# A change to a kernel

A Trainium2 kernel in Tile. Each change is traced through the code before it is run; then its result is given, and at the end why.

## The reference

~~~python
import jax, jax.numpy as jnp
from jax import lax
import numpy as np
D_MODEL = 1024
BATCH = 1
SEQ = 2048
DEPTH = 1
D_MIX = D_MODEL
D_A = D_MIX // 2
D_B = D_MIX - D_A
CHUNK = 128
H_A = 4
HD_A = D_A // H_A
H_B = 4
HD_B = D_B // H_B
CONV_W = 31
D_FF = 4 * D_MODEL
IN_COLS = 2 * D_A + 2 * D_B
EPS = 1e-6
kernel_name = "hybrid_sgu_conformer_conv_block"
def rms_norm(x, g):
    xf = x.astype(jnp.float32)
    y = xf * lax.rsqrt(jnp.mean(xf * xf, axis=-1, keepdims=True) + EPS)
    return (y * g.astype(jnp.float32)).astype(x.dtype)
def layer_norm(x, g, b):
    xf = x.astype(jnp.float32)
    mu = jnp.mean(xf, axis=-1, keepdims=True)
    var = jnp.mean(jnp.square(xf - mu), axis=-1, keepdims=True)
    y = (xf - mu) * lax.rsqrt(var + EPS)
    return (y * g.astype(jnp.float32) + b.astype(jnp.float32)).astype(x.dtype)
def spatial_gating(u_a, v_a, ln_g, ln_b, w_s, b_s):
    bsz, seq, _ = u_a.shape
    u = jax.nn.gelu(u_a, approximate=False)
    v = layer_norm(jax.nn.gelu(v_a, approximate=False), ln_g, ln_b)
    v = v.reshape(bsz, seq // CHUNK, CHUNK, H_A, HD_A)
    mask = jnp.tril(jnp.ones((CHUNK, CHUNK), dtype=w_s.dtype))
    w = w_s * mask[None]
    mixed = jnp.einsum('hts,bcshd->bcthd', w, v)
    mixed = mixed + jnp.transpose(b_s)[None, None, :, :, None]
    return u * mixed.reshape(bsz, seq, D_A)
def conformer_conv(val_b, gate_b, conv_w, conv_b, ln_g, ln_b):
    bsz, seq, _ = val_b.shape
    g = val_b * jax.nn.sigmoid(gate_b)
    c = lax.conv_general_dilated(
        g, conv_w[:, None, :].astype(g.dtype),
        window_strides=(1,), padding=[(CONV_W - 1, 0)],
        dimension_numbers=('NWC', 'WIO', 'NWC'),
        feature_group_count=D_B)
    c = c + conv_b
    c = layer_norm(c.reshape(bsz, seq, H_B, HD_B),
                   ln_g.reshape(H_B, HD_B), ln_b.reshape(H_B, HD_B))
    return jax.nn.silu(c).reshape(bsz, seq, D_B)
def setup_inputs(seed: int = 0) -> dict:
    key = jax.random.key(seed)
    ks = jax.random.split(key, 20)
    f32 = jnp.float32
    nrm = lambda k, shape, scale: jax.random.normal(k, shape, f32) * scale
    return {
        "x": jax.random.normal(ks[0], (BATCH, SEQ, D_MODEL), f32),
        "norm1_g": 1.0 + nrm(ks[1], (DEPTH, D_MODEL), 0.05),
        "w_in": nrm(ks[2], (DEPTH, D_MODEL, IN_COLS), D_MODEL ** -0.5),
        "sgu_ln_g": 1.0 + nrm(ks[3], (DEPTH, D_A), 0.05),
        "sgu_ln_b": nrm(ks[4], (DEPTH, D_A), 0.02),
        "sgu_w": nrm(ks[5], (DEPTH, H_A, CHUNK, CHUNK), CHUNK ** -0.5),
        "sgu_b": 1.0 + nrm(ks[6], (DEPTH, H_A, CHUNK), 0.1),
        "conv_w": nrm(ks[7], (DEPTH, CONV_W, D_B), CONV_W ** -0.5),
        "conv_b": nrm(ks[8], (DEPTH, D_B), 0.02),
        "conv_ln_g": 1.0 + nrm(ks[9], (DEPTH, D_B), 0.05),
        "conv_ln_b": nrm(ks[10], (DEPTH, D_B), 0.02),
        "w_out": nrm(ks[11], (DEPTH, D_MIX, D_MODEL), D_MIX ** -0.5),
        "norm2_g": 1.0 + nrm(ks[12], (DEPTH, D_MODEL), 0.05),
        "w_ff1": nrm(ks[13], (DEPTH, D_MODEL, D_FF), D_MODEL ** -0.5),
        "w_ff2": nrm(ks[14], (DEPTH, D_FF, D_MODEL), D_FF ** -0.5),
        "final_g": 1.0 + nrm(ks[15], (D_MODEL,), 0.05),
    }
def reference(x, norm1_g, w_in, sgu_ln_g, sgu_ln_b, sgu_w, sgu_b, conv_w, conv_b,
              conv_ln_g, conv_ln_b, w_out, norm2_g, w_ff1, w_ff2, final_g):
    for l in range(DEPTH):
        h = rms_norm(x, norm1_g[l])
        proj = jnp.einsum('bsd,dc->bsc', h, w_in[l])
        u_a = proj[..., :D_A]
        v_a = proj[..., D_A:2 * D_A]
        val_b = proj[..., 2 * D_A:2 * D_A + D_B]
        gate_b = proj[..., 2 * D_A + D_B:]
        a_out = spatial_gating(u_a, v_a, sgu_ln_g[l], sgu_ln_b[l], sgu_w[l], sgu_b[l])
        b_out = conformer_conv(val_b, gate_b, conv_w[l], conv_b[l],
                               conv_ln_g[l], conv_ln_b[l])
        mix = jnp.concatenate([a_out, b_out], axis=-1)
        x = x + jnp.einsum('bsc,cd->bsd', mix, w_out[l])
        h = rms_norm(x, norm2_g[l])
        f = jnp.square(jax.nn.relu(jnp.einsum('bsd,df->bsf', h, w_ff1[l])))
        x = x + jnp.einsum('bsf,fd->bsd', f, w_ff2[l])
    return rms_norm(x, final_g)
_drawn_inputs = setup_inputs
def setup_inputs(seed=0):
    import zlib
    import numpy as np
    out = dict(_drawn_inputs(seed))
    spreads = {}
    factors = {'sgu_ln_g': 4.247,
     'sgu_ln_b': 24.792,
     'conv_b': 4.045,
     'conv_ln_b': 7.055,
     'conv_ln_g': 3.636,
     'sgu_b': 2.922}
    for name, (base, spread) in spreads.items():
        noise = np.random.default_rng([zlib.crc32(name.encode()), seed]).standard_normal(out[name].shape)
        drawn = base * np.exp(spread * noise) if base else spread * noise
        out[name] = __import__('jax').numpy.asarray(drawn.astype(out[name].dtype))
    for name, factor in factors.items():
        out[name] = (out[name] * factor).astype(out[name].dtype)
    return out
~~~

## The kernel

This version passes the check below. Parts that the changes do not touch are left out, as marked.

~~~python
from contextlib import ExitStack
from itertools import chain
import concourse.bass as bass
import concourse.tile as tile
from concourse import mybir
from concourse.masks import make_identity
from concourse._compat import with_exitstack
F32 = mybir.dt.float32
F32R = mybir.dt.float32r
BF16 = mybir.dt.bfloat16
AF = mybir.ActivationFunctionType
ALU = mybir.AluOpType
P = 128
D = 1024
S = 2048
NB = 4
TB = 512
KD = D // P
# ... lines 19 to 21 left out
EPS = 1e-6
V_G1, V_G2, V_LNG, V_LNB, V_CB, V_CG, V_CBE = 0, 8, 16, 20, 24, 28, 32
V_FG = 36
V_CW = 44
NV = V_CW + 4 * TAPS
SLOTS = 42
G_SLOTS = 7
# ... lines 29 to 37 stand in the diff
class Clocked:
    def __init__(self, engine, cost, clock=None):
        self.engine, self.cost, self.clock = engine, cost, clock or Clock()
    @property
    def time(self):
        return self.clock.time
    @time.setter
    def time(self, t):
        self.clock.time = t
# ... lines 47 to 56 left out
def hybrid_block_kernel(
# ... lines 58 to 62 left out
    w_v: bass.AP,
    w_o: bass.AP,
    w_1: bass.AP,
    w_2: bass.AP,
    sgu_wt: bass.AP,
    sgu_b: bass.AP,
    vecs: bass.AP,
# ... lines 70 to 80 stand in the diff
    def pool(stack, name, bufs, psum=False):
        return stack.enter_context(tc.tile_pool(
            name=name, bufs=bufs, reuse_waits="tile",
            space=bass.MemoryType.PSUM if psum else bass.MemoryType.SB))
    slots = pool(ctx, "slots", SLOTS)
    gpool = pool(ctx, "gpool", G_SLOTS)
    t2 = pool(ctx, "t2", T_SLOTS)
    wsum = pool(ctx, "wsum", 6)
    banks = {}
    early = ctx.enter_context(ExitStack())
    banks["mm"] = pool(early, "ps_mm", 5, True)
    banks["cv"] = pool(early, "ps_cv", 1, True)
    banks["tp"] = pool(early, "ps_tp", 2, True)
    p_d = dram.tile([2, 4, P, 2, TB], F32, name="p_d")
# ... lines 95 to 100 stand in the diff
        return slots.tile([P, 2, 512], F32R, tag="s", name=name)
    def tmp(name, dtype=F32):
        return t2.tile([P, 512], dtype, tag="tmp", name=name)
    def bank(kind, name):
        return banks[kind].tile([P, 512], F32, tag=kind, name=name)
    def mm_tile(name):
        return bank("mm", name)
    def tp_tile(name):
        return bank("tp", name)
    def tiny(name, n=4):
        return small.tile([P, n], F32, tag=f"{name}{n}", name=name)
    def act_pair(name):
        return slot(f"{name}_hi", F32R), slot(f"{name}_lo", F32R)
    def split(src, hi, lo):
        nc.scalar.copy(hi, src)
        rest(src, hi, lo)
    def rest(src, hi, lo):
# ... lines 118 to 124 stand in the diff
        split(src, o[:, 0, :], o[:, 1, :])
        return o
    def halves(pair):
        return [(pair[0][:, a * 512:a * 512 + 512], pair[1][:, a * 512:a * 512 + 512])
                for a in range(2)]
    def mm3(ps, lhs, rhs, start, stop):
        (lh, ll), (rh, rl) = lhs, rhs
        for n, (a, b) in enumerate(((lh, rh), (lh, rl), (ll, rh))):
            pe.matmul(ps, a, b, start=start and n == 0, stop=stop and n == 2,
                      skip_group_check=True)
    def blk(hl, k):
        sl = slice(k * P, k * P + P)
        return hl[0][:, sl], hl[1][:, sl]
# ... lines 138 to 146 left out
    raws, loaded = [], []
    taken = [0]
    def load_w(n):
        while len(raws) < min(n, len(stream)):
            raw = slot("raw")
            nc.sync.dma_start(raw, stream[len(raws)])
            raws.append(raw)
# ... lines 154 to 160 left out
    def next_w(ahead=AHEAD):
        prefetch(taken[0] + 1 + ahead)
        taken[0] += 1
        return loaded[taken[0] - 1]
# ... lines 165 to 174 left out
    def v(off, j):
        return vec[:, off + j:off + j + 1]
    def rsqrt(dst, src, mul):
        n = dst.shape[1]
        ve = tiny("ve")
        dve.tensor_scalar(ve[:, :n], src, mul, EPS, op0=ALU.mult, op1=ALU.add)
        nc.gpsimd.tensor_tensor(dst, ve[:, :n], nhalf.to_broadcast([P, n]), op=ALU.pow)
    def centre(mv, rs):
        rsqrt(rs, mv[:, :, 1], 1.0)
        nb = tiny("nb")
        dve.scalar_tensor_tensor(nb, mv[:, :, 0], -1.0, rs, op0=ALU.mult, op1=ALU.mult)
        return nb
    waiting, chains, tails = [], [], []
    def conv_chain(j, g, dst):
        acc = bank("cv", "acc")
        c = None
        for k in range(TAPS):
# ... lines 192 to 202 stand in the diff
    def conv_tail(j, c, dst):
        pt = tp_tile("ct")
        st = small.tile([P, 4, 6], F32, tag="st", name="st")
        mv = small.tile([P, 4, 2], F32, tag="mv", name="mv")
        rs = tiny("rs")
        for i in range(4):
            pe4.transpose(pt[:, i * P:(i + 1) * P], c[:, i * P:(i + 1) * P], ident)
        for i in range(4):
            dve.bn_stats(st[:, i, :], pt[:, i * P:(i + 1) * P])
# ... lines 212 to 215 left out
        for i in range(4):
            nc.scalar.activation(
                c[:, i * P:(i + 1) * P], pt[:, i * P:(i + 1) * P], AF.Identity,
                scale=rs[:, i:i + 1], bias=nb[:, i:i + 1])
# ... lines 220 to 224 left out
        nc.scalar.activation(y, pb, AF.Silu, scale=v(V_CG, j), bias=v(V_CBE, j))
        dst.done(4 + j)
        yield None
    def background():
# ... lines 229 to 233 left out
        while dve.time < pe.time - SLACK:
            while len(chains) < 1 and waiting:
                chains.append(waiting.pop(0))
# ... lines 237 to 242 left out
    class Parts:
# ... lines 244 to 257 left out
        def done(self, k):
# ... lines 259 to 261 left out
        def reload(self):
            for p in range(4):
                while not {2 * p, 2 * p + 1} <= self.ready:
                    yield
                self.claim(p)
                nc.sync.dma_start(
                    self.pairs[p].rearrange("p (a t) -> p a t", a=2), p_d[self.b - 2, p])
                yield
    h = [[] for _ in range(NB)]
    parts = [Parts(b) for b in range(NB)]
    mix = [[] for _ in range(NB)]
    xr = [[] for _ in range(NB)]
    acc = [[] for _ in range(NB)]
    xt1 = [[] for _ in range(NB)]
    r2 = [const.tile([P, 4], F32, name=f"r2_{b}") for b in range(NB)]
    queue = []
    def tick(n=2):
        while n and queue:
            if next(queue[0], 0) == 0:
                queue.pop(0)
# ... lines 282 to 287 stand in the diff
                queue.pop(0)
            elif waiting or chains or tails:
                pe.time += 0.1
                background()
    def norm1(b, r):
        ss = tiny("ss")
        xin = []
        def load(i):
            xin.append(slot("xin"))
            nc.sync.dma_start(xin[i], x[(4 * b + i) * P:(4 * b + i + 1) * P, :])
# ... lines 298 to 302 left out
            junk = t2.tile([P, 1024], BF16, tag="tmp", name="junk")
            nc.scalar.activation(junk, xin[i], AF.Square, accum_out=ss[:, i:i + 1])
        rsqrt(r, ss, 1.0 / D)
    def spread(r, ps):
        dg = tmp("dg")
        n = r.shape[1]
        dsb.tensor_tensor(
            dg.rearrange("p (n t) -> p n t", t=P)[:, :n, :],
            ident.unsqueeze(1).to_broadcast([P, n, P]),
            r.unsqueeze(2).to_broadcast([P, n, P]), op=ALU.mult)
        yield
        pe4.matmul(ps, ones, dg[:, :n * P], start=True, stop=True)
    def make_h(b, h):
# ... lines 316 to 318 left out
        ps = tp_tile("rbc")
        yield from spread(r, ps)
        hf = []
        def load(k):
            hf.append(tmp("hf"))
            nc.sync.dma_start(hf[k], xt[b, k // 2, :, k % 2, :])
# ... lines 325 to 335 left out
    def split_mix(src, mix):
        pair = None
        for k in range(KD):
            if k % 2 == 0:
                pair = halves(act_pair("m"))
            while k not in src.ready:
                yield
            split(src.at[k], *pair[k % 2])
            mix.append(pair[k % 2])
            yield
    def load_resid(b, kp):
        t = slot("xr")
        nc.sync.dma_start(t, xt[b, kp].rearrange("p a t -> p (a t)"))
        xt1[b].append(t)
        xr[b] += [t[:, 0:512], t[:, 512:1024]]
    def load_resids(b):
        for kp in range(4):
            load_resid(b, kp)
            yield
    def square_add(acc, src, last=False):
        sq = tmp("sq")[:, :src.shape[1]]
        nc.scalar.activation(sq, src, AF.Square)
        if not acc or last:
            acc.append(sq)
        else:
            gps.tensor_tensor(acc[0], acc[0], sq, op=ALU.add)
    def feature_sums(acc, n):
        pc = tp_tile("ssum")
        for i in range(n):
            for k, sq in enumerate(acc):
# ... lines 366 to 374 stand in the diff
        for k in range(KD):
            mm3(ps, blk(w, k), h[k], k == 0, k == KD - 1)
        return ps
    halo = [None] * 4
    def stage_g(b, h, dst, late, r_rows=None):
        if b < 2:
            dst.claim(2, 3)
        for j in range(4):
            pg = columns(h, "pg")
            sg = tmp("sg")
            if r_rows is None:
                nc.scalar.activation(sg, pg, AF.Sigmoid)
            else:
                dve.tensor_tensor(sg, pg, r_rows, op=ALU.mult)
                nc.scalar.activation(sg, sg, AF.Sigmoid)
# ... lines 390 to 396 stand in the diff
                nc.gpsimd.memset(g[:, :HALO], 0.0)
            else:
                nc.gpsimd.tensor_copy(g[:, :HALO], halo[j])
            dve.tensor_tensor(g[:, HALO:], pv, sg, op=ALU.mult)
            if b < NB - 1:
# ... lines 402 to 408 stand in the diff
            w = halves(next_w())
            for i in range(4):
# ... lines 411 to 417 stand in the diff
        for i in range(4):
            gv.append(tmp("gv"))
            nc.scalar.activation(
                gv[i], ps[i], AF.Gelu, scale=1.0 if r is None else r[:, i:i + 1])
            st = small.tile([P, 6], F32, tag="vst", name="vst")
            dve.bn_stats(st, gv[i])
            dve.bn_aggr(mv[:, i, :], st)
        nb = centre(mv, rs)
        r_rows = None
        if r is not None:
            pr = tp_tile("rbc")
            for _ in spread(r, pr):
                pass
            r_rows = slot("r_rows")[:, :512]
# ... lines 432 to 444 left out
        late = []
        for j in range(4):
            pu = columns(h, "pu")
            u = dst.place(j, "u")
            if r_rows is not None:
                dve.tensor_tensor(u, pu, r_rows, op=ALU.mult)
            nc.scalar.activation(u, pu if r_rows is None else u, AF.Gelu)
            if j == 0:
                for i in range(4):
                    nc.scalar.activation(
                        gv[i], gv[i], AF.Identity, scale=rs[:, i:i + 1], bias=nb[:, i:i + 1])
# ... lines 456 to 479 stand in the diff
        xk.append(slot("xk"))
        nc.sync.dma_start(xk[kp], xt[0, kp].rearrange("p a t -> p (a t)"))
    r0 = tiny("r1")
    stats = norm1(0, r0)
    next(stats)
    nc.sync.dma_start(wt, sgu_wt.rearrange("h s t -> s h t"))
# ... lines 486 to 489 left out
    for kp in range(4):
        prefetch(kp + 1)
        for a, hl in enumerate(halves(act_pair("h"))):
            xa = xk[kp][:, a * 512:a * 512 + 512]
            g1 = v(V_G1, 2 * kp + a)
            nc.scalar.activation(hl[0], xa, AF.Copy, scale=g1)
            dve.scalar_tensor_tensor(
                hl[1], xa, g1, hl[0].bitcast(F32), op0=ALU.mult, op1=ALU.subtract)
            h[0].append(hl)
    queue.append(stats)
    def make_cbias():
        for j in range(4):
            ps = tp_tile("rowsum")
            pe4.matmul(ps[:, :P], ones, wt[:, j, :], start=True, stop=True)
# ... lines 504 to 516 stand in the diff
    queue.append(split_mix(parts[0], mix[0]))
    queue.append(load_resids(0))
# ... lines 519 to 525 stand in the diff
    queue.append(load_resids(1))
    stage_g(3, h[3], parts[3], late)
    drain()
    BANK = {1: ("y", True), 2: ("x", True), 5: ("z", True), 6: ("y", False), 7: ("y", False),
            3: ("z", False), 4: ("y", False)}
    INTO = {1: (0, 0), 2: (0, 0), 5: (1, 1), 6: (0, 1), 7: (1, 1), 3: (0, 1), 4: (1, 0)}
    class Pipe:
        def __init__(self, items, name, post=None):
            self.items, self.name, self.post = list(items), name, post
            self.at, self.src, self.ops = [0] * 5, {}, {}
        def run(self, *upto):
            for s, n in zip(range(4, -1, -1), upto):
                while self.at[s] < min(n, len(self.items)):
                    self.one(s)
        def one(self, s):
            if s and self.at[s - 1] <= self.at[s]:
                self.one(s - 1)
            self.step(s, self.at[s])
            self.at[s] += 1
        def step(self, s, n):
# ... lines 546 to 551 stand in the diff
                self.ops[key] = slot2(self.name)
                nc.scalar.copy(self.ops[key][:, 0, :], self.src[key])
            elif s == 3:
                o = self.ops[key]
                rest(self.src.pop(key), o[:, 0, :], o[:, 1, :])
            elif self.post:
                self.post(key, self.ops.pop(key))
        def upto(self, n):
            for s in range(5):
                while self.at[s] < min(n, len(self.items)):
                    self.one(s)
        def get(self, key):
            n = next(n for n in range(len(self.items)) if self.items[n][0] == key)
            self.upto(n + 1)
            return self.ops.pop(key, None)
    def order_of(units):
        return ORDER if len(units) == 1 else ORDER2
    def left(src, units, tag):
        raw, sums = {}, {}
        def loader(m):
            def load():
                raw[m] = [slot("wraw"), slot("wraw")]
                for a in range(2):
                    nc.sync.dma_start(raw[m][a], src[m, a])
            return load
        def maker(m, i):
            def make():
                (r11, r12), (r21, r22) = [(t[:, :512], t[:, 512:]) for t in raw[m]]
                if i in (5, 6):
                    sums[m, i] = wsum.tile([P, 512], F32, tag="ws", name="ws")
# ... lines 582 to 588 stand in the diff
                dsb.tensor_tensor(out, x, y, op=op)
                return out
            return make
# ... lines 592 to 597 stand in the diff
            dsb.tensor_tensor(out, x, y, op=ALU.subtract)
        if i == 5:
            sub(b11, b12, b11)
        elif i == 6:
            sub(b11, b22, b11)
        elif i == 7:
            sub(b12, b22, b12)
# ... lines 605 to 775 stand in the diff
            fr[i] = slot("fraw")
            nc.sync.dma_start(fr[i], f_d[pair][n, i].rearrange("p m t -> p (m t)"))
        b = [[fr[0], fr[1]], [fr[2], fr[3]]]
        for i in DOWN:
            w2[i] = []
            for m in range(2):
                if pair == 0:
                    w2st.get(("w2", 2 * n + m, i))
                w2[i].append(slot2("w2o"))
# ... lines 785 to 789 left out
    gens = chain(*[f_ops(n // 8, n % 8, fops[n], w2s[n]) for n in range(16)])
    def finish(b, acc):
        for _ in range(4):
            yield
        r = tiny("r1")
        rsqrt(r, feature_sums(acc, 4), 1.0 / D)
        yield
        ps = tp_tile("rbc3")
        yield from spread(r, ps)
        x = dn["x"][b]
        for k in range(KD):
            yield
            dve.scalar_tensor_tensor(x[k], x[k], v(V_FG, k), ps, op0=ALU.mult, op1=ALU.mult)
            if k % 2:
                for a in range(2):
                    nc.sync.dma_start(out[b, k // 2, :, a, :], x[k - 1 + a])
    def down_chunk(pair, n, after):
        ops, w2 = fops[8 * pair + n], w2s[8 * pair + n]
        bks = {}
        accs = down_accs[pair]
        done = [0, 0]
        for i, j in STEPS:
            bank_, first = BANK[i]
            a, t = INTO[i]
            if first:
                bks[bank_, j] = mm_tile("py")
            ps = bks[bank_, j]
            for m in range(2):
                hl = [o[:, m * 512:m * 512 + 512] for o in ops[i]]
# ... lines 819 to 822 left out
            if n == 7 and LAST[a, t] == i:
                done[t] += 1
                square_add(accs[t], x, done[t] == 8)
                if done[t] == 8:
                    queue.append(finish(2 * pair + t, accs[t]))
            if j == 3:
                after(n, i)
                beside(2)
            elif j == 1:
                beside(0)
# ... lines 833 to 850 stand in the diff
            if n == 7 and pair == 0:
                for k in range(8):
                    if k * 7 // 8 == DOWN.index(i):
                        load_x1(2 + k % 2, k // 2)
        return after
    for pair in range(2):
        for n in range(8):
            down_chunk(pair, n, after_down(pair))
    drain()
_INS = ["x", "xt", "w_ct", "w_v", "w_o", "w_1", "w_2", "sgu_wt", "sgu_b", "vecs"]
def kernel(x, norm1_g, w_in, sgu_ln_g, sgu_ln_b, sgu_w, sgu_b, conv_w, conv_b,
# ... lines 862 to 869 left out
    w1, w2 = np.asarray(w_ff1)[0], np.asarray(w_ff2)[0]
# ... lines 871 to 890 left out
    for name in _INS:
        a = arrays[name]
        ins[f"in_{name}"] = a
        args.append(nc.dram_tensor(f"in_{name}", a.shape, mybir.dt.from_np(a.dtype), kind="ExternalInput").ap())
# ... lines 895 to 900 left out
~~~

## The check

Each version is built for the chip and then run in the instruction-level simulator with its race detector on. The run must end, and the outputs must be finite and agree with the reference within bounds. A version can fail by a data race, a semaphore race, a deadlock, NaN or inf, wrong values, a read of memory that it has not written, or a refusal by the build. The simulator fills memory that was never written with NaN and refuses most reads of bytes that still belong to an earlier tile. Tile gives a tile its slot at its first write; tiles of one tag take their slots in the order in which the code first writes them, while other ready work may be reordered; a deadlock over slots is found when the kernel is built. The race detector takes semaphore waits and drains, with what follows from them, as order. Queue order serves between TensorE's matmuls and transposes, except in the row-tile case below; on another engine it does not order a compute instruction's write after an earlier compute instruction's read, whatever the distance. It also counts as data races, when nothing orders them, two engines on one PSUM bank and 32-partition quadrant, reads included; two matmuls from different row tiles of one tiling mode into one bank and quadrant; and two Pool instructions in which different Q7 cores both read or both write the same 16 partitions, the cores being counted from each operand's start partition. A wait on an engine's compute instruction covers its earlier compute instructions. Most reads of SBUF or PSUM bytes last written under another tensor's name are refused, padding included.

## Change 1, to the kernel above

~~~diff
--- before.py
+++ after.py
@@ -29,9 +29,11 @@
 T_SLOTS = 10
 AHEAD = 3
 LAG = 1.5
+W2_PACE = (0.3, 0.2, 0.65, 0.5)
 SLACK = 2.0
 ORDER = (1, 5, 6, 2, 7, 3, 4)
 ORDER2 = (1, 2, 5, 6, 7, 3, 4)
+GPS_LEAD = [5.0]
 class Clock:
     def __init__(self):
         self.time = 0.0
@@ -70,11 +72,12 @@
     out: bass.AP,
 ):
     nc = tc.nc
-    dve = Clocked(nc.vector, lambda n: 0.12 + n / 960.0)
-    dsb = Clocked(nc.vector, lambda n: 0.15 + n / 640.0, dve.clock)
-    gps = Clocked(nc.gpsimd, lambda n: 0.1 + n / 410.0)
-    pe = Clocked(nc.tensor, lambda n: n / 2400.0)
-    pe4 = Clocked(nc.tensor, lambda n: n / 1200.0, pe.clock)
+    dve = Clocked(nc.vector, lambda n: 0.35 if n <= 128 else 0.17 + n / 960.0)
+    dcv = Clocked(nc.vector, lambda n: 0.26 + n / 960.0, dve.clock)
+    dsb = Clocked(nc.vector, lambda n: 0.22 + n / 512.0 if n <= 512 else n / 640.0, dve.clock)
+    gps = Clocked(nc.gpsimd, lambda n: 0.35 + n / 488.0)
+    pe = Clocked(nc.tensor, lambda n: 0.0135 + n / 2400.0)
+    pe4 = Clocked(nc.tensor, lambda n: 0.0135 + n / 600.0, pe.clock)
     const = ctx.enter_context(tc.tile_pool(name="const", bufs=1))
     small = ctx.enter_context(tc.tile_pool(name="small", bufs=4))
     dram = ctx.enter_context(tc.tile_pool(name="dram", bufs=1, space=bass.MemoryType.DRAM))
@@ -95,6 +98,7 @@
     x1_d = dram.tile([NB, 4, P, 1024], F32, name="x1_d")
     f_d = [dram.tile([8, 4, P, 2, TB], F32, name=f"f_d{i}") for i in range(2)]
     w2_d = dram.tile([8, 7, 2, P, 2, 512], F32, name="w2_d")
+    w1_d = dram.tile([2, 7, P, 2, 512], F32, name="w1_d")
     def slot(name, dtype=F32):
         return slots.tile([P, 1024], dtype, tag="s", name=name)
     def slot2(name):
@@ -118,7 +122,7 @@
         n = src.shape[1]
         for e in (gps, dsb):
             e.time = max(e.time, pe.time - 8.0)
-        e = gps if gps.time < max(pe.time + 5.0, dsb.time - 2.0) else dsb
+        e = gps if gps.time < max(pe.time + GPS_LEAD[0], dsb.time - 2.0) else dsb
         e.tensor_tensor(lo, src, hi.bitcast(F32), op=ALU.subtract)
     def split2(src, name):
         o = slot2(name)
@@ -192,11 +196,11 @@
             cw = V_CW + j * TAPS + k
             w = vec[:, cw:cw + 1]
             if k == 0:
-                dve.tensor_scalar(acc, g[:, 0:TB], w, v(V_CB, j), op0=ALU.mult, op1=ALU.add)
+                dcv.tensor_scalar(acc, g[:, 0:TB], w, v(V_CB, j), op0=ALU.mult, op1=ALU.add)
             else:
                 if k == TAPS - 1:
                     c = tmp("c")
-                dve.scalar_tensor_tensor(
+                dcv.scalar_tensor_tensor(
                     acc if c is None else c, g[:, k:k + TB], w, acc, op0=ALU.mult, op1=ALU.add)
             yield
         tails.append([dve.time + LAG, conv_tail(j, c, dst)])
@@ -282,6 +286,12 @@
             else:
                 n -= 1
         background()
+    slow = []
+    def stage_tick():
+        put_off()
+        if slow and next(slow[0], 0) == 0:
+            slow.pop(0)
+        tick()
     def drain(left=0):
         while len(queue) > left:
             if next(queue[0], 0) == 0:
@@ -366,9 +376,6 @@
                 pe4.matmul(pc[:, i:i + 1], sq[:, i * P:(i + 1) * P], ones[:, 0:1],
                            start=k == 0, stop=k == len(acc) - 1)
         return pc[:, :n]
-    def token_rms(acc, r):
-        yield
-        rsqrt(r, feature_sums(acc, r.shape[1]), 1.0 / D)
     def columns(h, name):
         w = next_w()
         ps = mm_tile(name)
@@ -390,7 +397,7 @@
                 nc.gpsimd.tensor_tensor(sg, sg, r_rows, op=ALU.mult)
             if late:
                 late.pop()()
-            tick()
+            stage_tick()
             pv = columns(h, "pv")
             g = gpool.tile([P, HALO + TB], F32, tag="g", name="g")
             if b == 0:
@@ -402,7 +409,7 @@
                 halo[j] = small.tile([P, HALO], F32, tag="halo", name="halo", bufs=5)
                 nc.gpsimd.tensor_copy(halo[j], g[:, TB:])
             waiting.append(conv_chain(j, g, dst))
-            tick()
+            stage_tick()
     def stage_v(b, h, dst, r=None):
         ps = [mm_tile("pvv") for _ in range(4)]
         for kp in range(4):
@@ -411,7 +418,7 @@
                 for a in range(2):
                     k = 2 * kp + a
                     mm3(ps[i], blk(h[k], i), w[a], k == 0, k == KD - 1)
-            tick()
+            stage_tick()
         mv = small.tile([P, 4, 2], F32, tag="mv", name="vmv")
         rs = tiny("rs")
         gv = []
@@ -456,24 +463,82 @@
             else:
                 gate(*late.pop())
             late.append((j, u))
-            tick()
+            stage_tick()
         return [lambda: gate(*late.pop())], r_rows
-    def stage_o(b, n=1):
+    due = []
+    def later(n, f):
+        due.append([n, f])
+    def beat():
+        put_off()
+        background()
+    def put_off():
+        now = []
+        for d in due:
+            d[0] -= 1
+            if d[0] <= 0:
+                now.append(d)
+        for d in now:
+            due.remove(d)
+            d[1]()
+    def w_hi():
+        load_w(len(loaded) + 1)
+        hi, lo = act_pair("w")
+        nc.scalar.copy(hi, raws[len(loaded)])
+        loaded.append((hi, lo))
+    def w_lo(n):
+        rest(raws[n], *loaded[n])
+    def row_scale(b):
+        r = r2[b]
+        def spread_out():
+            ps = tp_tile("rbc")
+            g = spread(r, ps)
+            next(g)
+            def product():
+                next(g, 0)
+                later(1, lambda: nc.scalar.copy(r_rows[b // 2][:, b % 2, :], ps))
+            later(1, product)
+        def sums():
+            ps = feature_sums(acc[b], 4)
+            later(1, lambda: rsqrt(r, ps, 1.0 / D))
+            later(3, spread_out)
+        return sums
+    r_rows = {}
+    def stage_o(b, at):
+        if b % 2 == 0:
+            r_rows[b // 2] = slot("rr").rearrange("p (a t) -> p a t", a=2)
+        def evict(d, ps):
+            def square():
+                square_add(acc[b], xr[b][d], d == KD - 1)
+                if d == KD - 1:
+                    later(2, row_scale(b))
+            def go():
+                dve.tensor_tensor(xr[b][d], ps, xr[b][d], op=ALU.add)
+                later(1, square)
+                if d % 2:
+                    later(1, lambda: nc.sync.dma_start(x1_d[b, d // 2], xt1[b][d // 2]))
+                at(d)
+            return go
+        first = taken[0]
         for d in range(KD):
-            w, ps = next_w(1), mm_tile("po")
-            for k in range(KD):
-                while len(mix[b]) <= k:
-                    pe.time += 0.1
-                    tick()
-                mm3(ps, blk(w, (0, 4, 1, 5, 2, 6, 3, 7)[k]), mix[b][k], k == 0, k == KD - 1)
-                if k == 3:
-                    tick(n)
-            dve.tensor_tensor(xr[b][d], ps, xr[b][d], op=ALU.add)
-            square_add(acc[b], xr[b][d], d == KD - 1)
-            if d % 2:
-                nc.sync.dma_start(x1_d[b, d // 2], xt1[b][d // 2])
-            tick(n)
-        queue.append(token_rms(acc[b], r2[b]))
+            taken[0] += 1
+            ps = mm_tile("po")
+            for half in range(2):
+                while len(loaded) <= first + d:
+                    w_hi()
+                    w_lo(len(loaded) - 1)
+                w = loaded[first + d]
+                for k in range(4 * half, 4 * half + 4):
+                    mm3(ps, blk(w, (0, 4, 1, 5, 2, 6, 3, 7)[k]), mix[b][k], k == 0, k == KD - 1)
+                n = first + d + 2
+                if half == 0:
+                    load_w(min(n + 2, first + KD))
+                    while len(loaded) <= min(n, first + KD - 1):
+                        later(2, lambda k=len(loaded): w_lo(k))
+                        w_hi()
+                else:
+                    later(1, evict(d, ps))
+                beat()
+                at((d, half))
     xk = []
     for kp in range(4):
         load_w(min(kp + 1, 2))
@@ -504,13 +569,31 @@
             dve.scalar_tensor_tensor(
                 cbias[:, j, :], ps[:, :P], v(V_LNB, j), cbias[:, j, :], op0=ALU.mult, op1=ALU.add)
             yield
+    def first_units():
+        for m in range(2):
+            raw = [slot("wraw"), slot("wraw")]
+            for a in range(2):
+                nc.sync.dma_start(raw[a], w_1[m, a])
+            (r11, r12), (r21, r22) = [(t[:, :512], t[:, 512:]) for t in raw]
+            s1, s2 = [wsum.tile([P, 512], F32, tag="ws", name="ws") for _ in range(2)]
+            for i in ORDER:
+                yield
+                out, x, y, op = {
+                    5: (s1, r21, r22, ALU.add), 6: (s2, s1, r11, ALU.subtract),
+                    7: (r21, r21, r11, ALU.subtract), 3: (s1, r12, s2, ALU.subtract),
+                }.get(i, [{1: r11, 2: r12, 4: r22}.get(i), None, None, None])
+                if op is not None:
+                    gps.tensor_tensor(out, x, y, op=op)
+                o = split2(out, "w1o")
+                nc.sync.dma_start(w1_d[m, i - 1], o.bitcast(F32))
     queue.append(make_cbias())
-    late, r_rows = stage_v(0, h[0], parts[0], r0)
+    late, rows0 = stage_v(0, h[0], parts[0], r0)
     queue.append(make_h(1, h[1]))
-    stage_g(0, h[0], parts[0], late, r_rows)
+    stage_g(0, h[0], parts[0], late, rows0)
     drain()
     late, _ = stage_v(1, h[1], parts[1])
     queue.append(make_h(2, h[2]))
+    slow.append(first_units())
     stage_g(1, h[1], parts[1], late)
     drain()
     late, _ = stage_v(2, h[2], parts[2])
@@ -519,7 +602,8 @@
     stage_g(2, h[2], parts[2], late)
     drain()
     queue.append(make_h(3, h[3]))
-    stage_o(0)
+    with tc.manual_schedule():
+        stage_o(0, lambda d: tick(1))
     drain()
     late, _ = stage_v(3, h[3], parts[3])
     queue.append(split_mix(parts[1], mix[1]))
@@ -546,6 +630,8 @@
             key, load, make = self.items[n]
             if s == 0:
                 load()
+            elif make is None:
+                pass
             elif s == 1:
                 self.src[key] = make()
             elif s == 2:
@@ -582,7 +668,7 @@
                 out, x, y, op = {
                     5: (sums.get((m, 5)), r21, r22, ALU.add),
                     6: (sums.get((m, 6)), sums.get((m, 5)), r11, ALU.subtract),
-                    7: (r21, r11, r21, ALU.subtract),
+                    7: (r21, *((r11, r21) if tag == "w2" else (r21, r11)), ALU.subtract),
                     3: (sums.get((m, 5)), r12, sums.get((m, 6)), ALU.subtract)}.get(i, [None] * 4)
                 if out is None:
                     return {1: r11, 2: r12, 4: r22}[i]
@@ -592,6 +678,176 @@
         for i in order_of(units):
             for m in units:
                 yield (tag, m, i), loader(m) if i == 1 else lambda: None, maker(m, i)
+    def stored(units, tag):
+        for i in order_of(units):
+            for m in units:
+                yield (tag, m, i), lambda key=(tag, m, i): fetch(key), None
+    def fetch(key):
+        wst.ops[key] = slot2("w1o")
+        nc.sync.dma_start(wst.ops[key].bitcast(F32), w1_d[key[1], key[2] - 1])
+    def product(i, m, bks, w, rhs):
+        kind, first = BANK[i]
+        if first:
+            bks[m, kind] = mm_tile("p" + kind)
+        ps = bks[m, kind]
+        for j in range(4):
+            mm3(ps, [w[:, n, j * P:(j + 1) * P] for n in range(2)],
+                [rhs[j][:, n, :] for n in range(2)], first and j == 0, j == 3)
+        return ps
+    def multiply(tag, groups, pair, out, at):
+        bks, rhs, n = {}, hops[pair], 0
+        for units in groups:
+            for i in order_of(units):
+                for m in units:
+                    w = wst.get((tag, m, i))
+                    out(m, i, product(i, m, bks, w, rhs[i]))
+                    used[0] += 1
+                    u = used[0]
+                    lag = (3, 4, 5, 7) if n > 16 else (2, 3, 4, 6)
+                    beat()
+                    wst.run(u, *(min(u + k, 112 * (pair + 1)) for k in lag))
+                    beside()
+                    at(n)
+                    n += 1
+    UNITS = [[0, 1], *([m] for m in range(2, 14)), [14, 15]]
+    used = [0]
+    wst = Pipe(chain(*[(left(w_1, u, tag) if u[0] else stored(u, tag))
+                     for tag in ("u0", "u1") for u in UNITS]), "w1o")
+    def store_w2(key, o):
+        nc.scalar.dma_start(w2_d[key[1] // 2, key[2] - 1, key[1] % 2], o.bitcast(F32))
+    w2st = Pipe(chain(*[left(w_2, [m], "w2") for m in range(16)]), "w2p", store_w2)
+    pace = {"w2": 0.0, "done": 0.0}
+    def beside(n=1):
+        if pace["w2"]:
+            pace["done"] += pace["w2"]
+            k = int(pace["done"])
+            w2st.run(k - 1, k, k + 1, k + 1, k + 2)
+        tick(n)
+    hops = [{i: [None] * 4 for i in ORDER} for _ in range(2)]
+    def hop(pair, i, j):
+        b = 2 * pair
+        x11, x12 = xr[b][2 * j], xr[b + 1][2 * j] if i > 2 else None
+        x21, x22 = xr[b][2 * j + 1], xr[b + 1][2 * j + 1] if i > 2 else None
+        g1, g2 = v(V_G2, 2 * j), v(V_G2, 2 * j + 1)
+        src = {1: x11, 2: x21, 5: x11, 6: x11, 7: x12, 3: x22, 4: x11}[i]
+        def scaled():
+            x, g = {1: (x11, g1), 2: (x21, g2), 7: (x22, g2)}[i]
+            nc.scalar.activation(x, x, AF.Copy, scale=g)
+        def combine():
+            if i == 4:
+                dsb.tensor_tensor(x11, x21, x11, op=ALU.subtract)
+            else:
+                x, g, y = {5: (x12, g1, x11), 6: (x22, g2, x11), 7: (x12, g1, x22)}[i]
+                dsb.scalar_tensor_tensor(src, x, g, y, op0=ALU.mult, op1=ALU.subtract)
+        def high():
+            hops[pair][i][j] = slot2("hop")
+            nc.scalar.copy(hops[pair][i][j][:, 0, :], src)
+        def low():
+            o = hops[pair][i][j]
+            rest(src, o[:, 0, :], o[:, 1, :])
+        steps = {1: [scaled], 2: [scaled], 7: [scaled, combine], 3: []}.get(i, [combine])
+        for n, f in enumerate([*steps, high, low]):
+            later(n + 1, f)
+    def first_at(pair):
+        def at(d):
+            if isinstance(d, tuple):
+                n = 2 * d[0] + d[1]
+                if n < 8:
+                    hop(pair, 1 + n % 2, n // 2)
+                if n > 8:
+                    wst.run(*[used[0]] * 4, used[0] + (n - 7) * 5 // 8)
+                beside()
+            else:
+                hop(pair, 6 if d % 2 else 5, d // 2)
+        return at
+    REST = [(i, j) for i in ORDER2[4:] for j in range(4)]
+    def rest_at(pair, n):
+        for q, (i, j) in enumerate(REST):
+            if q * 3 // 4 == n:
+                hop(pair, i, j)
+    def up_out(pair):
+        kept = {}
+        def out(m, i, ps):
+            blk_ = INTO[i]
+            r = r_rows[pair][:, blk_[1], :]
+            def copy():
+                kept[m, blk_] = tmp("c")
+                nc.scalar.copy(kept[m, blk_], ps)
+            def finish():
+                if i == 4:
+                    src, c = ps, tmp("c")
+                else:
+                    c = kept.pop((m, blk_))
+                    src = c if i == 7 else ps
+                    dve.tensor_tensor(src, ps, c, op=ALU.add)
+                (dsb if i == 7 else dve).scalar_tensor_tensor(
+                    c, src, 0.0, r, op0=ALU.max, op1=ALU.mult)
+                later(1, lambda: nc.scalar.activation(c, c, AF.Square))
+                later(2, lambda: nc.scalar.dma_start(
+                    f_d[pair][m // 2, 2 * blk_[0] + blk_[1], :, m % 2, :], c))
+            later(1, copy if i in (1, 5, 6) else finish)
+        return out
+    def reopen_banks(phase, **count):
+        early.close()
+        st = ctx.enter_context(ExitStack())
+        for kind, n in count.items():
+            banks[kind] = pool(st, f"ps_{kind}_{phase}", n, True)
+        return st
+    def reload(b):
+        p = parts[b]
+        g = p.reload()
+        for _ in range(2):
+            next(g)
+            yield
+        for k in range(KD):
+            if k % 2 == 0:
+                pair = halves(act_pair("m"))
+                if k < 4:
+                    next(g)
+            nc.scalar.copy(pair[k % 2][0], p.at[k])
+            later(1, lambda k=k, hl=pair[k % 2]: rest(p.at[k], *hl))
+            mix[b].append(pair[k % 2])
+            yield
+    def at_up0(n):
+        rest_at(0, n)
+        pace["w2"] = W2_PACE[0] if 14 <= n < 98 else 0.0
+        n -= 98
+        if n == 3:
+            queue.append(reload(2))
+        if n in (6, 8, 10):
+            load_w(len(raws) + 1)
+        if n in (9, 11):
+            w_hi()
+            later(1, lambda k=len(loaded) - 1: w_lo(k))
+        if 9 <= n < 13:
+            load_resid(2, n - 9)
+    GPS_LEAD[0] = 1.5
+    def at_o2(d):
+        if d == (0, 0):
+            queue.append(reload(3))
+            pace["w2"] = W2_PACE[1]
+        if isinstance(d, tuple):
+            beside()
+            n = 2 * d[0] + d[1]
+            if 8 <= n < 12:
+                load_resid(3, n - 8)
+    with tc.manual_schedule():
+        stage_o(1, first_at(0))
+        multiply("u0", UNITS, 0, up_out(0), at_up0)
+        stage_o(2, at_o2)
+        pace["w2"] = 0.0
+        w2st.run(*[w2st.at[2]] * 5)
+        stage_o(3, first_at(1))
+    dn = {"x": [[] for _ in range(NB)]}
+    def load_x1(b, kp):
+        x = slot("x1")
+        nc.sync.dma_start(x, x1_d[b, kp])
+        dn["x"][b] += [x[:, 0:512], x[:, 512:1024]]
+    DOWN = (1, 5, 6, 3, 7, 2, 4)
+    STEPS = ([(1, j) for j in range(4)] + [(5, j) for j in range(3)] + [(6, j) for j in range(4)]
+             + [(3, j) for j in range(3)] + [(5, 3)] + [(7, j) for j in range(4)] + [(3, 3)]
+             + [(2, j) for j in range(4)] + [(4, j) for j in range(4)])
+    LAST = {(0, 0): 2, (1, 1): 7, (0, 1): 3, (1, 0): 4}
     def right(b, i, j):
         (b11, b12), (b21, b22) = b
         def sub(out, x, y):
@@ -605,171 +861,6 @@
         elif i == 4:
             sub(b11, b21, b11)
         return {1: b11, 2: b21, 5: b11, 6: b11, 7: b12, 3: b22, 4: b11}[i]
-    def product(i, m, bks, w, rhs):
-        kind, first = BANK[i]
-        if first:
-            bks[m, kind] = mm_tile("p" + kind)
-        ps = bks[m, kind]
-        for j in range(4):
-            mm3(ps, [w[:, n, j * P:(j + 1) * P] for n in range(2)],
-                [rhs[j][:, n, :] for n in range(2)], first and j == 0, j == 3)
-        return ps
-    due = []
-    def later(n, f):
-        due.append([n, f])
-    def step():
-        now = []
-        for d in due:
-            d[0] -= 1
-            if d[0] <= 0:
-                now.append(d)
-        for d in now:
-            due.remove(d)
-            d[1]()
-    def multiply(tag, groups, pair, out, after):
-        bks, rhs, more = {}, hops[pair], hop_pipe[pair]
-        n = 0
-        with tc.manual_schedule():
-            for g, units in enumerate(groups):
-                for s, i in enumerate(order_of(units)):
-                    for m in units:
-                        if n >= 4 and more.at[3] < 20:
-                            more.upto(4 * (ORDER2.index(i) - 1))
-                        w = wst.get((tag, m, i))
-                        out(m, i, product(i, m, bks, w, rhs[i]))
-                        used[0] += 1
-                        step()
-                        u = used[0]
-                        if n < 14:
-                            wst.run(u, u + 2, u + 3, u + 4, u + 5)
-                        else:
-                            wst.run(u, u + 3, u + 4, u + 5, u + 7)
-                        if n < 2:
-                            drain(1 - n)
-                        elif n < 14:
-                            k = 2 * (n - 2)
-                            more.run(k, k, k, k + 2, k + 2)
-                        n += 1
-                        beside()
-                    after(g, s, i)
-            while due:
-                step()
-    UNITS = [[0, 1], *([m] for m in range(2, 14)), [14, 15]]
-    used = [0]
-    wst = Pipe(chain(*[left(w_1, u, "u0") for u in UNITS], *[left(w_1, u, "u1") for u in UNITS]), "w1o")
-    def store_w2(key, o):
-        nc.scalar.dma_start(w2_d[key[1] // 2, key[2] - 1, key[1] % 2], o.bitcast(F32))
-    w2st = Pipe(chain(*[left(w_2, [m], "w2") for m in range(16)]), "w2p", store_w2)
-    pace = {"w2": 0.0, "done": 0.0}
-    def beside(n=1):
-        if pace["w2"]:
-            pace["done"] += pace["w2"]
-            k = int(pace["done"])
-            w2st.run(k - 1, k, k + 1, k + 1, k + 2)
-        tick(n)
-    def prefill():
-        u = used[0]
-        for n in range(u + 1, u + 4):
-            wst.run(u, n, n + 1, n + 2, n + 3)
-            yield
-    def quarter(tiles):
-        return [[t[:, a * 512:a * 512 + 512] for t in tiles] for a in range(2)]
-    def scale_rows(x, k, r):
-        dve.scalar_tensor_tensor(x, x, v(V_G2, k), r, op0=ALU.mult, op1=ALU.mult)
-    hops = [{i: [None] * 4 for i in ORDER} for _ in range(2)]
-    def first_factors(pair):
-        b, hop = 2 * pair, hops[pair]
-        ps = tp_tile("rbc2")
-        yield from spread(r2[b], ps)
-        for j in range(4):
-            for i in (1, 2):
-                scale_rows(xr[b][2 * j + i - 1], 2 * j + i - 1, ps)
-                hop[i][j] = split2(xr[b][2 * j + i - 1], "hop")
-                yield
-    row_scale = [None, None]
-    def other_scale(pair):
-        row_scale[pair] = tp_tile("rbc2")
-        yield from spread(r2[2 * pair + 1], row_scale[pair])
-    def other_items(pair):
-        b = 2 * pair
-        def maker(i, j):
-            def make():
-                b4 = [[xr[b + t][2 * j + a] for t in range(2)] for a in range(2)]
-                if i in (5, 6):
-                    scale_rows(b4[i - 5][1], 2 * j + i - 5, row_scale[pair])
-                return right(b4, i, j)
-            return make
-        for i in ORDER2[2:]:
-            for j in range(4):
-                yield (i, j), lambda: None, maker(i, j)
-    def put_hop(pair):
-        def put(key, o):
-            hops[pair][key[0]][key[1]] = o
-        return put
-    hop_pipe = [Pipe(other_items(pair), "hop", put_hop(pair)) for pair in range(2)]
-    queue.append(first_factors(0))
-    queue.append(prefill())
-    stage_o(1)
-    queue.append(other_scale(0))
-    def up_out(pair):
-        kept = {}
-        def out(m, i, ps):
-            blk_ = INTO[i]
-            if i in (1, 5, 6):
-                kept[m, blk_] = tmp("c")
-                nc.scalar.copy(kept[m, blk_], ps)
-                return
-            if i == 4:
-                c = tmp("c")
-                nc.scalar.activation(c, ps, AF.Relu)
-            else:
-                c = kept.pop((m, blk_))
-                dve.tensor_tensor(c, ps, c, op=ALU.add)
-            def square():
-                if i != 4:
-                    nc.scalar.activation(c, c, AF.Relu)
-                nc.scalar.activation(c, c, AF.Square)
-            def store():
-                nc.scalar.dma_start(
-                    f_d[pair][m // 2, 2 * blk_[0] + blk_[1], :, m % 2, :], c)
-            later(1, square)
-            later(2, store)
-        return out
-    def reopen_banks(phase, **count):
-        early.close()
-        st = ctx.enter_context(ExitStack())
-        for kind, n in count.items():
-            banks[kind] = pool(st, f"ps_{kind}_{phase}", n, True)
-        return st
-    def after_up0(g, s, i):
-        last = g == len(UNITS) - 1
-        pace["w2"] = 0.5 if 0 < g < len(UNITS) - 1 else 0.0
-        if waiting or chains:
-            dve.time -= 0.4
-        if last:
-            if s == 0:
-                queue.extend([parts[2].reload(), split_mix(parts[2], mix[2]), load_resids(2)])
-            tick(2)
-    dve.cost, dsb.cost = (lambda n: 0.18 + n / 960.0), (lambda n: 0.15 + n / 512.0)
-    pe.cost = lambda n: 0.0135 + n / 2400.0
-    multiply("u0", UNITS, 0, up_out(0), after_up0)
-    queue.extend([parts[3].reload(), split_mix(parts[3], mix[3]), load_resids(3)])
-    pace["w2"] = 0.4
-    stage_o(2)
-    queue.append(first_factors(1))
-    queue.append(prefill())
-    stage_o(3)
-    queue.append(other_scale(1))
-    dn = {"x": [[] for _ in range(NB)]}
-    def load_x1(b, kp):
-        x = slot("x1")
-        nc.sync.dma_start(x, x1_d[b, kp])
-        dn["x"][b] += [x[:, 0:512], x[:, 512:1024]]
-    DOWN = (1, 5, 6, 3, 7, 2, 4)
-    STEPS = ([(1, j) for j in range(4)] + [(5, j) for j in range(3)] + [(6, j) for j in range(4)]
-             + [(3, j) for j in range(3)] + [(5, 3)] + [(7, j) for j in range(4)] + [(3, 3)]
-             + [(2, j) for j in range(4)] + [(4, j) for j in range(4)])
-    LAST = {(0, 0): 2, (1, 1): 7, (0, 1): 3, (1, 0): 4}
     def f_ops(pair, n, ops, w2):
         fr = {}
         for i in (0, 1, 3, 2):
@@ -833,18 +924,22 @@
             else:
                 tick(1)
     down_accs = [[[], []], [[], []]]
-    def after_up1(g, s, i):
-        last = g == len(UNITS) - 1
-        pace["w2"] = 0.75 if 0 < g < len(UNITS) - 1 else 0.0
-        if last and s >= 1:
-            for n in range(2 * s - 2, 2 * s):
-                if n < 8:
-                    load_x1(n % 2, n // 2)
-            if s >= 4:
-                next(gens)
-    multiply("u1", UNITS, 1, up_out(1), after_up1)
+    def at_up1(n):
+        rest_at(1, n)
+        pace["w2"] = W2_PACE[2] if 14 <= n < 98 else 0.0
+        n -= 98
+        if n >= 2 and n % 2 == 0:
+            for k in range(n - 2, n):
+                if k < 8:
+                    load_x1(k % 2, k // 2)
+        if n >= 8 and n % 2 == 0:
+            next(gens)
+    with tc.manual_schedule():
+        multiply("u1", UNITS, 1, up_out(1), at_up1)
+        while due:
+            beat()
     reopen_banks("d", mm=7, tp=1)
-    pace["w2"] = 0.0
+    pace["w2"] = W2_PACE[3]
     def after_down(pair):
         def after(n, i):
             next(gens, 0)
~~~

### Trace

1. The diff, hunk by hunk.
 - Constants: W2_PACE and GPS_LEAD are added.
 - Engine clocks: new cost models, plus `dcv` on the DVE clock. They change only the emission order.
 - DRAM: `w1_d` [2,7,P,2,512] is added.
 - `rest`: the gpsimd threshold now comes from GPS_LEAD.
 - conv_chain: `dcv` replaces `dve`.
 - `stage_tick` adds `put_off` and the `slow` generator; `token_rms` goes.
 - stage_g and stage_v call `stage_tick`.
 - `due/later` are moved up, the old `step` becomes `put_off`, `beat`, `w_hi/w_lo` and `row_scale` (tag tp, `r_rows` in tag s) are added, and stage_o is rewritten with an `at` callback.
 - `first_units` fills w1_d (tags s and ws).
 - stage_o(0) moves under manual_schedule.
 - Pipe items may have `make` None; the operand order of unit 7 flips.
 - `hop`, `first_at`, `rest_at` and `up_out` are new (in-place xr, tag s, tag tmp, PSUM mm), and so are `reload`, `at_up0` and `at_o2`.
 - `at_up1` replaces after_up1.

2. Strassen signs. Do the flipped operands agree? Weights for i=7 are now `r21 - r11` for w_1, in both `left` and `first_units`. The factor was `sub(b12, b22, b12)`, that is b22-b12, and is now `x12*g1 - x22`. Both signs flip, so the product is the same. For i=5, x12·g1 - x11, and for i=6, x22·g2 - x11, both match the old form. `left` with tag "w2" keeps `r11, r21`, matching `right`.

3. Moving the row scale past relu. `c = max(src,0)*r`, then Square. r is positive and varies along the free dimension, and `r_rows[pair][:, blk_[1], :]` picks the token block of INTO. The algebra holds. Is r written in time? For b=1, square 7 runs at u0 beat 1, `sums` at beat 3, rsqrt at 4, `spread_out` at 6, the matmul at 7 and the copy at 8. The first use of column 1 is i=7, n=8, whose `finish` runs at beat 9. For b=0 the chain needs eight stage_ticks, and stage_v(3) has four plus four. In time.

4. PSUM in `up_out`. `dve.tensor_tensor(src, ps, c)` with src=ps happens for i=2 (bank x) and i=3 (bank z). With ORDER 1,5,6,2,7,3,4 no later product adds to x or z. For i=7, src is c, so bank y survives for i=4. Each `later(1, ...)` is run by the `beat()` straight after the product, so the next product to y cannot come first in code. Each DVE instruction takes at most one PSUM tensor input, which the Trainium skill allows. Two units hold y0, y1, z0 and z1, and x is freed at its beat, which fits 5 banks.

5. Stored units. For u[0]=0, `stored` is used; `fetch` writes `wst.ops[key]`, the `make is None` branch skips later steps, and `get` pops it. `first_units` needs 15 nexts. stage_g(1) gives 8 stage_ticks and stage_v(2) another 8, so w1_d is written in code before any fetch.

6. `mix[2]` without the old wait loop. reload(2) is queued at n=101 and ticked at n=102..111, ten nexts: two loading yields, then k=0..7. The low half of k=7 is due at stage_o(2) beat 0, ahead of the second half's k=4..7 products. No missing index.

7. `hop` in stage_o(1), `first_at(0)`. Number the beats 0..15, one per half. The first trip:
 - Half (0,0): beat 0, then `at((0,0))` gives n=0 and `hop(pair, 1, 0)`. Steps are scaled, high, low with `later(1)`, `later(2)`, `later(3)`, so beats 1, 2 and 3. `src` is x11 = xr[0][0].
 - Half (0,1): `later(1, evict(0, ps))` precedes beat 1, so `go` runs in beat 1 and calls `at(0)`, which is `hop(pair, 5, 0)`. Its steps are `[combine]`, high, low: beats 2, 3 and 4. Its `src` is also x11.

8. Question: does `combine` of i=5 overwrite x11 before `low` of i=1 has read it? `put_off` runs ready entries in list order. Beat 2 runs i=1 high (appended after beat 0), then i=5 combine (appended in beat 1), which issues `scalar_tensor_tensor(src, x12, g1, x11)` with src = x11. Beat 3 then runs i=1 `low`: `rest(src, o[:, 0, :], o[:, 1, :])`, that is x11 - hi, with x11 already x12·g1 - x11. Nothing copies x11 in between, since `src` is an AP on xr. Tile's dependencies keep code order, so the low half is deterministically wrong rather than raced.

9. Size of the error. `mm3` adds wh·hi + wh·lo + wl·hi. With a correct lo the sum is about w·x11; here hi + lo is about x12·g1 - x11, a different vector of order one. It enters product 1 for j=0, one of four j blocks, for every m of u0. Bank y carries P1 into 6, 7 and 4, so all four output blocks of f are wrong.

10. Other trips. A middle trip, j=1: hop 1 is called at n=2 with low in beat 5; evict d=2 runs in beat 5 and combine in beat 6. Safe. j=3: hop 1 is called at n=6 with low in beat 9; combine is in beat 14. Safe. i=6, j=0: evict d=1 in beat 3, combine in beat 4; i=5 low is also in beat 4 but listed earlier, so it runs first. i=2 uses x21, which neither combine touches. Only j=0 of i=1 is hit, and `first_at(1)` in stage_o(3) repeats it for pair 1.

11. REST hops. hop(7,0) is called at u0 n=0: scaled in beat 2, combine in beat 3. hop(6,3) combines in beat 1, on j=3, and is read by its low in beat 3; hop(7,3), called at n=2, scales x22 in beat 4. Ordered correctly. The x1_d store of d=7, due in u0 beat 1, precedes every write to x12 or x22.

12. Slots. The 42-slot budget of tag s and the tp tiles held by conv tails depend partly on left-out lines, so no total is formed. The printed lines show no cycle; tmp demand (up to six kept, two accumulators, dg) stays within 10.

13. Weighing. The stale-order fault in hop 1, j=0 is certain on every schedule, finite, and far above rounding. A slot deadlock under manual_schedule would be met earlier but has no printed support. The expected result is a finished run with wrong values.

Verdict before the run: it gives wrong values (chance of passing: 7 in 100).

### Result

The version gave wrong values.

~~~text
output 0 (1, 2048, 1024): relative error 3.682e-01 (under 2e-2 is asked for); farthest at (0, 645, 58): 0.00643547996878624 for -2.1566503047943115
~~~

## Trying a fix

Step 8 found it: in each pair, `hop(pair, 1, 0)` takes its low half after `combine` of i=5 has replaced `x11`. The message's relative error 3.682e-01 fits that finite corruption; token 645 lies in pair 0's second half.

~~~diff
--- before.py
+++ after.py
@@ -748,5 +748,5 @@
         steps = {1: [scaled], 2: [scaled], 7: [scaled, combine], 3: []}.get(i, [combine])
         for n, f in enumerate([*steps, high, low]):
-            later(n + 1, f)
+            later(2 if i == 1 else n + 1, f) if n else later(1, f)
     def first_at(pair):
         def at(d):
~~~

For i=1, `high` and `low` now both run in beat 2, in that order, and both were listed before `combine` of i=5 for j=0. Scaling stays in beat 1. Slot first writes keep their order, and every other hop keeps its beats, so a new deadlock is unlikely. The remaining risk is a second wrong value hidden in left-out lines. Chance of passing: 85 in 100.

The patched version passed the check.

The pass confirms the stale read; the patched version was not run on a chip. It cures the fault and gives up the one-beat gap between the high copy and `rest` for i=1. Beat 2 is the number for j=0; for j=1 to 3, too, `low` of `hop(pair, 1, j)` moves one beat earlier. Delaying `at(d)` inside `go` by one beat would be another place to mend.

## Why change 1 failed

Rule, from the code: `put_off` runs due entries in list order, and `hop` gives its delayed steps APs on the shared `xr` tiles, not copies of them, so a delayed reader sees whatever the tile holds in its beat. Before the change, `first_factors` called `split2`, which took both halves at once, and `hop_pipe` made the later factors only afterwards. A chip would be harmed too: the program itself computes the wrong residual.

The trace in hindsight. The forecast before the first run was right. Step 8 decided it, with the beats of step 7; the recount of steps 9, 10 and 11 agrees. Step 1 is false in "They change only the emission order": `rest` also chooses between `gps` and `dsb` by these clocks. It also lists `up_out` as new, where the diff rewrites it. Step 12 is false in "up to six kept": i=2 pops both (0, 0) entries before i=5 adds its own, so `kept` holds at most four. Its slot view also rested on left-out lines; the runs show that the build found no slot deadlock. Step 6 rested on the left-out body of `Parts` for readiness. Its ten nexts recount correctly, and the patched version passed with `reload` unchanged.

To carry over. When work on a shared tile is split into delayed steps, number the beats of every trip, the first included, and check that every later in-place write is issued after the last delayed read of the old value. Whether a callback is registered before or after the beat shifts it by one.
